# A change to a kernel

A Trainium2 kernel in raw Bass. Each change is traced through the code before it is run; then its result is given, and at the end why.

## The inputs

From the reference program:

~~~python
D_MODEL = 1024
BATCH = 1
SEQ = 1024
DEPTH = 1
MIX_WIDTH = D_MODEL
PLE_DIM = 256
DA_WIDTH = MIX_WIDTH // 2
DA_HEADS = 4
DA_V_DIM = DA_WIDTH // DA_HEADS
DA_HEAD_DIM = DA_V_DIM // 2
ROT_DIM = DA_HEAD_DIM // 4
ROPE_THETA = 500000.0
Q_BLOCK = 128
HG_WIDTH = MIX_WIDTH - DA_WIDTH
HG_HEADS = 4
HG_KEY_DIM = HG_WIDTH // HG_HEADS
HG_VAL_DIM = HG_WIDTH // HG_HEADS
CHUNK = 64
D_FF = 2816
CONV_WIDTH = 3
EPS = 1e-6
IN_SPLIT_SIZES = (
    DA_HEADS * 2 * DA_HEAD_DIM,
    DA_HEADS * 2 * DA_HEAD_DIM,
    DA_HEADS * DA_V_DIM,
    HG_HEADS * HG_KEY_DIM,
    HG_HEADS * HG_KEY_DIM,
    HG_HEADS * HG_KEY_DIM,
    HG_HEADS * HG_VAL_DIM,
    HG_HEADS * HG_VAL_DIM,
)
IN_COLS = sum(IN_SPLIT_SIZES)
IN_SPLIT_POINTS = tuple(int(c) for c in np.cumsum(IN_SPLIT_SIZES)[:-1])
HEAD_DIM = 64
CONV_HEADS = 4
ATTN_HEADS = 8
SGU_HEADS = 4
CONV_W = CONV_HEADS * HEAD_DIM
ATTN_W = ATTN_HEADS * HEAD_DIM
SGU_W = SGU_HEADS * HEAD_DIM
D_MIX = CONV_W + ATTN_W + SGU_W
def setup_inputs(seed=0):
    out = dict(first_inputs(seed))
    for name, value in second_inputs(seed + 1).items():
        if name != "x":
            out[name + "_2"] = value
    return out
def setup_inputs(seed=0):
    import zlib
    import numpy as np
    out = dict(_drawn_inputs(seed))
    spreads = {}
    factors = {'lam_q1': 64.0,
     'hg_lb_gamma': 3.104,
     'ffn_conv_b': 5.149,
     'norm_ple_g': 6.537,
     'q_norm_g_2': 5.144,
     'k_norm_g_2': 7.132,
     'sgu_norm_g_2': 6.376,
     'sgu_b_2': 4.696,
     'norm3_g_2': 36.358}
    for name, (base, spread) in spreads.items():
        noise = np.random.default_rng([zlib.crc32(name.encode()), seed]).standard_normal(out[name].shape)
        drawn = base * np.exp(spread * noise) if base else spread * noise
        out[name] = jnp.asarray(drawn.astype(out[name].dtype))
    for name, factor in factors.items():
        out[name] = (out[name] * factor).astype(out[name].dtype)
    return out
~~~

## The kernel

This version passes the check below. Parts that the changes do not touch are left out, as marked.

~~~python
import itertools
from contextlib import ExitStack
import numpy as np
import concourse.bass as bass
from concourse import mybir
F32 = mybir.dt.float32
F32R = mybir.dt.float32r
I32 = mybir.dt.int32
ALU = mybir.AluOpType
ACT = mybir.ActivationFunctionType
AX_X = mybir.AxisListType.X
P = 128
T = 1024
HALF = 512
KT = 8
FT = 22
FT2 = 32
PT = 2
# ... lines 19 to 22 left out
HEADS = 4
# ... lines 24 to 45 left out
U_DA = 0
U_HG = U_DA + 3 * HEADS
U_OUT = U_HG + 5 * HEADS
U_OUTH = U_OUT + KT
U_PLE = U_OUTH + KT
# ... lines 51 to 54 left out
U_SU = U_CV1 + 3
U_OUT2 = U_SU + 2
U_PLE2 = U_OUT2 + KT
# ... lines 58 to 71 left out
Q_MIX, Q_FFN, Q_PLE, Q_1, Q_2, Q_3 = range(0, 6 * KT, KT)
H_MIX, H_PLE, H_1, H_3 = range(0, 4 * KT, KT)
E_A22, E_S1, E_S3, E_A11, E_S2, E_A12, E_S4 = range(7)
B_OF = ("T4", "T1", "T3", "B11", "T2", "B21", "B22")
BANK = (0, 1, 2, 3, 4, 3, 4)
BANK_FIRST = (0, 4, 1, 6, 5, 6, 5)
PRE = 5
# ... lines 79 to 84 stand in the diff
        self.entry0, self.full0, self.pair0, self.group0 = entry0, full0, pair0, group0
        self.n_pairs = groups * pairs
        self.first_due, self.second_due = DUE[turn]
        self.full = 7 * self.n_pairs + 2 * KT * groups
        self.kinds = []
        for q in range(self.n_pairs):
# ... lines 91 to 100 left out
        self.before = [max([m for m in range(n) if self.slot[m] == self.slot[n]], default=None)
                       for n in range(self.entries)]
    def begins(self, q):
        return q % self.pairs == 0 and q > 0
    def place(self, e):
        return self.slot[e - self.entry0]
# ... lines 107 to 109 left out
    def entry(self, q, i):
        return self.entry0 + self.index["pair", q, i]
    def down_entry(self, g, c):
        return self.entry0 + self.index["down", g, c]
    def emb_entry(self, v, h):
        return self.entry0 + self.index["emb", v, h]
    def done(self, q, i):
        return self.full0 + 7 * q + i + 1 + 2 * KT * self.downs_before(q, i)
    def down_done(self, g, n):
        pairs = 7 * self.pairs * (g + 1) + (PRE if g + 1 < self.groups else 0)
        return self.full0 + pairs + 2 * KT * g + n + 1
# ... lines 121 to 124 left out
def first_loads(ff, q, g=None, c=None):
    before = 0 if ff is FF1 else FF1.n_pairs + 2 * FF1.groups
# ... lines 127 to 129 left out
    groups = 0 if q == 0 else (q - 1) // ff.pairs
    return before + q + 1 + 2 * groups
DUE = ((E_S3, E_A11), (E_A22, E_S1))
FF1 = Plan(0, G1, 2, 0, 0, 0, 0, (1, 3, 0, 2), (2, 3, 0, 1), 19)
FF2 = Plan(1, G2, 1, FF1.entries, FF1.full, FF1.n_pairs, G1, (0, 2, 1, 3), (0, 1, 2, 3), 13)
# ... lines 135 to 137 left out
def half_no(u, hf):
    return 2 * u + hf + 1
# ... lines 140 to 142 left out
def filling(u0, n, slots, nk=KT, first=0, end=None):
# ... lines 144 to 183 left out
def bass_two_blocks(nc, io):
    ctx = ExitStack()
    with ctx:
        def at(name, cols, off, dt=F32, parts=P):
            shape = [parts, *cols] if isinstance(cols, tuple) else [parts, cols]
            return nc.alloc_sbuf_tensor_at(name, shape, dt, offset=SBUF_BASE + off)
        def sem(name):
            return ctx.enter_context(nc.semaphore(name))
        KB = 1024
        a_hi = at("a_hi", (KT, T), 0, F32R)
# ... lines 194 to 198 left out
        w_raw = at("w_raw", (2, T), 160 * KB)
        w_hi = at("w_hi", (2, T), 168 * KB, F32R)
        w_lo = at("w_lo", (2, T), 176 * KB, F32R)
        rstd = at("rstd", T, 184 * KB)
        TMP = 188 * KB
        pad_a = at("pad_a", (2, 1032), TMP)
        sq = at("sq", (2, 1032), TMP)
        c_buf = at("c_buf", T, TMP + 8256)
        ss = at("ss", T, TMP + 8256 + 4096)
# ... lines 208 to 221 left out
        S0 = 64 * KB
        xpart = [at(f"part{k}", T, (16 + 4 * k if k < 4 else 32 + 4 * k) * KB) for k in range(KT)]
# ... lines 224 to 281 left out
        gv = at("gv", (2, T), S0 + 20 * KB)
        gu = at("gu", (2, T), TMP)
        gvt = at("gvt", (2, KT, P), S0 + 48 * KB)
# ... lines 285 to 293 stand in the diff
        fsq2 = at("fsq2", (2, T), S0 + 8 * KB)
        fss = at("fss", (2, T), S0 + 48 * KB)
        class Operands:
            def __init__(self, name, places, hidden):
                self.comb = [[at(f"{name}_comb{n}{j}", (4, HALF), pl[n] * KB, F32R) for n in range(2)]
                             for j, pl in enumerate(places)]
                self.stage = [at(f"{name}_stage{j}", (4, HALF), pl[1] * KB) for j, pl in enumerate(places)]
                self.lower = [[at(f"{name}_lower{n}{j}", T, pl[2 + n] * KB, F32R) for n in range(2)]
                              for j, pl in enumerate(places)]
                self.first = [[at(f"{name}_first{n}{j}", HALF, pl[4 + n] * KB, F32R) for n in range(2)]
                              for j, pl in enumerate(places)]
                self.hidden = [[at(f"{name}_hid{n}{t}", T, hidden[n][t] * KB, F32R) for t in range(NB)]
                               for n in range(2)]
            def block(self, name, j, low):
                if name == "B11":
                    return self.first[j][low][:, :]
                if name in ("B21", "B22"):
# ... lines 311 to 320 stand in the diff
        pad = at("pad", 1032, TMP)
        uv = at("uv", (2, HALF), TMP + 4128)
        uv_row = uv[:, :, :].rearrange("p a b -> p (a b)")
        conv = at("conv", T, TMP + 8256 + 4096)
        def ring(tile, r):
            return tile[:, r // 2, r % 2 * HALF:(r % 2 + 1) * HALF]
# ... lines 327 to 333 left out
        w_in = [sem(f"w_in{s}") for s in range(2)]
        w_hi_done = sem("w_hi_done")
        w_split = sem("w_split")
        acc_full = sem("acc_full")
        acc_free = sem("acc_free")
        x_in = [sem(f"x_in{k}") for k in range(KT)]
        x_out = sem("x_out")
        out_done = sem("out_done")
        h_hi = sem("h_hi")
        h_lo = sem("h_lo")
        sq_ready = sem("sq_ready")
        ss_ready = sem("ss_ready")
# ... lines 346 to 419 left out
        e_hi_done = sem("e_hi_done")
        e_lo = sem("e_lo")
        f_full = sem("f_full")
# ... lines 423 to 427 left out
        t_lo = sem("t_lo")
# ... lines 429 to 431 left out
        hid_ready = sem("hid_ready")
        hid_sq = sem("hid_sq")
        hid_hi = sem("hid_hi")
        hid_lo = sem("hid_lo")
        f_hi = sem("f_hi")
        f_lo = sem("f_lo")
        p_in = sem("p_in")
        p_hi = sem("p_hi")
        p_lo = sem("p_lo")
        pg_sig = sem("pg_sig")
        lam_ready = sem("lam_ready")
        g_ready = sem("g_ready")
        ho_mm = sem("ho_mm")
# ... lines 445 to 457 left out
        def _(sp_):
# ... lines 459 to 509 left out
            def weights(name, u0, n, cols=(T, T), first=0, skip=0):
                src = io[name]
                def load(i, s, u):
                    sp_.wait_ge(w_split, u - 1)
                    sp_.dma_start(w_raw[:, s, 0:cols[s]],
                                  src[bass.ds(2 * i + s + skip, 1), :, 0:cols[s]].rearrange("u p n -> (u p) n")
                                  ).then_inc(w_in[s], 16)
# ... lines 517 to 534 stand in the diff
                elif i == 0:
                    sp_.wait_ge(s_ready, 4 * (n - 1) + 3)
                elif i == 1:
                    sp_.wait_ge(s_ready, 4 * (n - 1) + 4)
                elif i == 2:
                    sp_.wait_ge(e_lo, ff.entry(q - 1, E_S3) + 1)
                else:
                    sp_.wait_ge(e_lo, ff.entry(q - 1, E_A22) + 1)
# ... lines 543 to 548 stand in the diff
                if c == 0 and ff.group0 + g:
                    sp_.wait_ge(e_lo, (ff.down_entry(g - 1, 2) if g else FF1.down_entry(G1 - 1, 2)) + 1)
                elif c == 1 and last and ff.begins(q):
                    sp_.wait_ge(e_lo, ff.down_entry(g - 1, 3) + 1)
                elif c == 1:
                    sp_.wait_ge(s_ready, 4 * (ff.pair0 + q) + 3)
                elif c >= 2:
                    sp_.wait_ge(e_lo, ff.down_entry(g, c - 2) + 1)
                src = io[name][g, :, c * HALF:(c + 1) * HALF]
                if c % 2:
                    sp_.dma_start(quarter[0], src).then_inc(quarter_in[0], 16)
                else:
                    sp_.dma_start(chunk[:, :], src).then_inc(chunk_in, 16)
            def load_emb(ff, name, v, h):
                if v:
                    sp_.wait_ge(e_lo, ff.emb_entry(0, h) + 1)
                elif h:
                    sp_.wait_ge(e_lo, ff.entry(ff.n_pairs - 1, E_A22) + 1)
                    sp_.wait_ge(s_ready, 4 * (ff.pair0 + ff.n_pairs - 1) + 1)
                else:
                    sp_.wait_ge(e_lo, ff.entry(ff.n_pairs - 1, E_S3) + 1)
# ... lines 570 to 579 stand in the diff
                    if ff.begins(q):
                        load_chunk(ff, second, g - 1, 0)
                    if q + 1 < ff.n_pairs:
                        load_quarter(ff, first, q + 1, 3)
                        load_quarter(ff, first, q + 1, 2)
# ... lines 585 to 598 stand in the diff
                    load_emb(ff, emb_name, 1, h)
                for u in range(u0, u0 + 2):
                    sp_.wait_ge(e_lo, (ff.emb_entry(1, 1) if u > u0 else ff.down_entry(ff.groups - 1, 3)) + 1)
                    sp_.dma_start(w_raw[:, u % 2, :], io[emb_name][NE + u - u0]).then_inc(w_in[u % 2], 16)
            feed_forward_weights(FF1, "w_gu", "w_dn", "p", "w_ple", U_PLE)
            weights("w_ple", U_PLE, KT, first=1, skip=NE)
# ... lines 605 to 610 left out
        def _(pool):
# ... lines 612 to 618 left out
            def split(u0, n, cols=(T, T)):
# ... lines 620 to 640 left out
                else:
                    with pool.Fori(0, n // 2, 1) as i:
                        for s in range(2):
                            one_unit(u0 + 2 * i + s, s, u0 // 2 + i, False)
            def sums_of_squares(q, k):
                pool.wait_ge(sq_ready, q + k + 1)
                if k:
                    pool.wait_ge(ss_ready, q + k)
# ... lines 649 to 675 stand in the diff
                        pool.wait_ge(quarter_in[i], 16 * (n + 2 * ff.turn + 1))
# ... lines 677 to 722 stand in the diff
            mm = nc.tensor.matmul
            def k_step(u, hf, k, s, hi, lo, nk, bank=None, free=None):
                bank = hf if bank is None else bank
                if k == 0 and hf == 0:
                    pe.wait_ge(w_split, u + 1)
                if k == 0 and free is not None:
                    pe.wait_ge(acc_free, free)
                elif k == 0 and bank == hf and not (isinstance(u, int) and half_no(u, hf) <= 2):
                    pe.wait_ge(acc_free, half_no(u, hf) - 2)
                cols = slice(hf * HALF, hf * HALF + HALF)
                wh, wl = w_hi[:, s, k * P:(k + 1) * P], w_lo[:, s, k * P:(k + 1) * P]
# ... lines 734 to 756 left out
            def gated_half(u, hf, k):
# ... lines 758 to 762 left out
                cols = slice(hf * HALF, hf * HALF + HALF)
                wh, wl = w_hi[:, u % 2, k * P:(k + 1) * P], w_lo[:, u % 2, k * P:(k + 1) * P]
# ... lines 765 to 798 left out
            def product_step(ff, of, q, i, j, bank, start, stop, done):
                r = ff.place(ff.entry(q, i))
                w = slice(j * P, (j + 1) * P)
                wh, wl = ring(w_hi, r)[:, w], ring(w_lo, r)[:, w]
                hi, lo = of.block(B_OF[i], j, 0), of.block(B_OF[i], j, 1)
                mm(ps[:, bank, :], wh, hi, start=start, stop=False, skip_group_check=True)
                mm(ps[:, bank, :], wh, lo, start=False, stop=False, skip_group_check=True)
                last = mm(ps[:, bank, :], wl, hi, start=False, stop=stop, skip_group_check=True)
                if done:
                    last.then_inc(f_full, 1)
# ... lines 809 to 823 left out
            def downward(ff, of, g):
                for c in range(4):
                    r = ff.place(ff.down_entry(g, c))
                    pe.wait_ge(e_lo, ff.down_entry(g, c) + 1)
                    for t in range(2):
                        for hf in range(2):
# ... lines 830 to 833 left out
                            cols = slice(hf * HALF, (hf + 1) * HALF)
                            for k in range(NB):
# ... lines 836 to 838 left out
                                wh, wl = ring(w_hi, r)[:, w], ring(w_lo, r)[:, w]
# ... lines 840 to 843 left out
                            last.then_inc(f_full, 1)
            def embed(ff, v):
                n = ff.pair0 + ff.n_pairs - 1
                for h in range(2):
                    r = ff.place(ff.emb_entry(v, h))
                    pe.wait_ge(e_lo, ff.emb_entry(v, h) + 1)
                    for t in range(2):
                        for hf in range(2):
# ... lines 852 to 854 left out
                            else:
                                pe.wait_ge(f_read, 7 * n + 5)
                            if e == KT:
# ... lines 858 to 883 stand in the diff
                product(ff, of, 0, 5)
                pe.wait_ge(acc_free, half_no(u_last, 1))
                st_bcast(n_stat, 1, 2)
                product(ff, of, 0, 6)
                for q in range(1, ff.n_pairs):
                    for i in range(7):
                        if i == PRE and ff.begins(q):
                            downward(ff, of, q // ff.pairs - 1)
                        product(ff, of, q, i)
                embed(ff, 0)
                downward(ff, of, ff.groups - 1)
                embed(ff, 1)
# ... lines 896 to 1257 left out
        def _(dve):
# ... lines 1259 to 1266 left out
            def col(name, j=0, n=1):
                return vec[:, bass.ds(VEC[name] + j, n)]
# ... lines 1269 to 1282 left out
            def prep(q, k, gain, xk, h):
                dve.wait_ge(h_hi, h + k + 1)
                stt(a_lo[:, k, :], xk, gain, a_hi[:, k, :].bitcast(F32), ALU.mult,
                    ALU.subtract).then_inc(h_lo, 1)
                dve.wait_ge(sq_ready, q + k + 1)
                if q + k:
                    dve.wait_ge(ss_ready, q + k)
                tt(ss[:, :], ss[:, :], sq[:, k % 2, 0:T], ALU.add).then_inc(ss_ready, 1)
# ... lines 1291 to 1396 left out
            def low(h, t, m):
                dve.wait_ge(qk_high, 4 * h + 2 * (1 - t) + m + 1)
                r, o = slice(64 * m, 64 * m + 64), slice(64 * (1 - m), 64 * (1 - m) + 64)
                hi = (dkk if t else dqs)[h % 2][m][r, :].bitcast(F32)
                ins = tt(dkl[h % 2][r, :] if t else dqs[h % 2][m][o, :], dq[h % 2][r, t, :], hi, ALU.subtract)
                if m:
                    ins.then_inc(qk_low, 1)
# ... lines 1404 to 1470 left out
            for h in range(HEADS):
# ... lines 1472 to 1482 left out
                def decay_pairs(l):
                    src, first = decays(l)
# ... lines 1485 to 1517 left out
                def decay(l, g):
                    hs, n = 1 << l, HALF >> (l + 1)
                    src, first = decays(l)
# ... lines 1521 to 1590 left out
            def staged(of, jj, gain):
# ... lines 1592 to 1599 left out
                stt(t4, b[:, 0:HALF], g4, t2, ALU.mult, ALU.subtract).then_inc(t_stage, 1)
            def lows(of, which, jj, gain):
                k, k4 = jj, jj + KPAIR
                t0 = 3 * (KPAIR * which + jj)
                dve.wait_ge(t_hi, t0 + 1)
                stt(of.first[jj][1][:, :], x[:, k, 0:HALF], col(gain, k), of.first[jj][0][:, :].bitcast(F32),
                    ALU.mult, ALU.subtract).then_inc(t_lo, 1)
                dve.wait_ge(t_hi, t0 + 2)
                stt(of.lower[jj][1][:, :], x[:, k4, :], col(gain, k4), of.lower[jj][0][:, :].bitcast(F32),
                    ALU.mult, ALU.subtract).then_inc(t_lo, 1)
# ... lines 1610 to 1615 stand in the diff
                    step(stt(x[:, k, :], x[:, k, :], col("final", k), rstd[:, :], ALU.mult, ALU.mult))
                nc.vector.memset(ss[:, :], 0.0).then_inc(ss_zero, 1)
                dve.wait_ge(xf_ready, 2)
# ... lines 1619 to 1626 stand in the diff
                    elif n in (1, 3):
                        staged(of, n // 2, gain)
                    elif n == 5:
                        dve.wait_ge(b_free, 1)
                        staged(of, 2, gain)
# ... lines 1632 to 1637 stand in the diff
                dve.wait_ge(f_full, ff.down_done(g, n))
                tt(x[:, u, c], ps[:, 5 + (2 * KT * (ff.group0 + g) + n) % 3, :], x[:, u, c],
                   ALU.add).then_inc(x_add, 1)
            def last_down(ff, h, gain):
                g = ff.groups - 1
                def low(k):
                    dve.wait_ge(h_hi, h + k + 1)
                    stt(a_lo[:, k, :], x[:, k, :], col(gain, k), a_hi[:, k, :].bitcast(F32), ALU.mult,
                        ALU.subtract).then_inc(h_lo, 1)
                dve.wait_ge(hid_lo, NB * (ff.group0 + g) + NB)
                nc.vector.memset(ss[:, :], 0.0).then_inc(ss_zero, 1)
# ... lines 1649 to 1672 left out
            def hidden_low(of, n, k, src):
                dve.wait_ge(hid_hi, n + 1)
                tt(of.hidden[1][k][:, :], src, of.hidden[0][k][:, :].bitcast(F32), ALU.subtract).then_inc(hid_lo, 1)
# ... lines 1676 to 1681 left out
            nc.vector.memset(ss[:, :], 0.0).then_inc(ss_zero, 1)
            for n in range(KT):
                k = KORD[n]
                dve.wait_ge(acc_free, half_no(U_OUT + n, 1))
                add_to_x(U_OUTH + n, k, xpart[n], 2 * (n % 2))
                dve.wait_ge(acc_free, half_no(U_OUTH + n, 1))
                if n % 2:
                    staged(of1, n // 2, "norm_ffn")
# ... lines 1690 to 1695 stand in the diff
            def gated_tile(q):
                n = 7 * q
                bk = BANK if q else BANK_FIRST
                gate = pad[:, 1:T + 1]
                some = adds(FF1, q)
# ... lines 1701 to 1791 left out
            def weights(p, n, hh):
                _, _, w, masked = SEGS[n]
                s = NSEG * p + n
                a = sa[:, 2 * (s % 2) + hh, 0:w]
                dve.wait_ge(sa_done, 2 * s + hh + 1)
                if masked:
                    step(tt(a[:, w - P:w], a[:, w - P:w], ctri[:, :], ALU.mult))
                dve.wait_ge(scanned, 2 * s + hh + 1)
                if s >= 2:
                    dve.wait_ge(sw_tr, 2 * (s - 2) + hh + 1)
                top = T if masked else T - SEGS[n - 1][2]
                tt(sw[:, 2 * (s % 2) + hh, 0:w], a, srem[:, hh, top - w + 1:top + 1],
                   ALU.mult).then_inc(sw_ready, 1)
# ... lines 1805 to 1906 left out
        def _(act):
            def av(out, in_, f, **kw):
                return nc.scalar.activation(out, in_, f, **kw)
# ... lines 1910 to 1917 left out
            def col(name, j=0, n=1):
                return vec[:, VEC[name] + j:VEC[name] + j + n]
            def dcol(name, j=0, n=1):
                return der[:, DER[name] + j:DER[name] + j + n]
            def prep(q, k, gain, xk):
                av(a_hi[:, k, :], xk, ACT.Copy, scale=gain).then_inc(h_hi, 1)
                if q + k >= 2:
                    act.wait_ge(ss_ready, q + k - 1)
                av(sq[:, k % 2, 0:T], xk, ACT.Square).then_inc(sq_ready, 1)
# ... lines 1927 to 2041 left out
            for h in range(HEADS):
# ... lines 2043 to 2077 left out
                act.wait_ge(acc_free, half_no(u + 4, 1))
                av(hg[:, :], hg[:, :], ACT.Silu).then_inc(silu_done, 1)
                act.wait_ge(ho_mm, h + 1)
                av(mix[:, HEADS + h, :], banks(6), ACT.Copy).then_inc(ho_out, 1)
                act.wait_ge(ho_out, h + 1)
                av(hkd_flat, mix[:, HEADS + h, :], ACT.Square).then_inc(o_sq, 1)
            st_sqrt(N_HG + HEADS - 1, 8)
            def rounded(first, last, m):
                act.wait_ge(mix_ready, m)
                for k in range(first, last):
                    av(b_hi[:, k, :], mix[:, k, :], ACT.Copy).then_inc(f_hi, 1)
            def load_x(source):
# ... lines 2090 to 2098 stand in the diff
                    act.wait_ge(ss_ready, q + n - 1)
                av(sq[:, n % 2, 0:T], x[:, KORD[n], :], ACT.Square).then_inc(sq_ready, 1)
            def highs(of, jj, gain):
                av(of.first[jj][0][:, :], x[:, jj, 0:HALF], ACT.Copy, scale=col(gain, jj)).then_inc(t_hi, 1)
                av(of.lower[jj][0][:, :], x[:, jj + KPAIR, :], ACT.Copy, scale=col(gain, jj + KPAIR)).then_inc(t_hi, 1)
            def output_weights_high(u, cols):
                act.wait_ge(w_split, u)
                act.wait_ge(w_in[u % 2], 16 * (u // 2 + 1))
                act.wait_ge(acc_full, half_no(u - 2, 1))
                av(w_hi[:, u % 2, 0:cols], w_raw[:, u % 2, 0:cols], ACT.Copy).then_inc(w_hi_done, 1)
# ... lines 2109 to 2118 stand in the diff
                av(emb[k][:, hf * HALF:(hf + 1) * HALF], ps[:, 2 * (e // KT) + e % 3, :], ACT.Copy).then_inc(e_out, 1)
            def entry_high(ff, e):
                if e >= ff.entry0 + ff.entries:
# ... lines 2122 to 2124 left out
                if before is not None:
                    held, a, b = ff.kinds[before]
                    if held == "pair":
                        act.wait_ge(f_full, ff.done(a, b))
                    elif held == "down":
                        act.wait_ge(f_full, ff.down_done(a, 4 * b + 3))
# ... lines 2131 to 2133 left out
                if kind == "emb":
                    act.wait_ge(quarter_in[2 + i], 16 * ff.emb_loads(q))
                    src = quarter[2 + i]
                elif kind == "down" and i % 2:
                    act.wait_ge(quarter_in[0], 16 * first_loads(ff, None, q, i))
                    src = quarter[0]
                elif kind == "down":
                    act.wait_ge(chunk_in, 16 * (2 * (ff.group0 + q) + i // 2 + 1))
                    src = chunk[:, :]
                elif i == E_A11:
                    act.wait_ge(quarter_in[0], 16 * first_loads(ff, q))
                    src = quarter[0]
                elif i == E_A12:
                    act.wait_ge(quarter_in[1], 16 * (n + 1))
                    src = quarter[1]
                elif i == E_A22:
                    act.wait_ge(quarter_in[3], 16 * (n + 2 * ff.turn + 1))
                    src = quarter[3]
                elif i == E_S3:
                    act.wait_ge(s_ready, 4 * n + 2)
                    src = quarter[2]
                else:
                    act.wait_ge(s_ready, 4 * n + {E_S1: 1, E_S2: 3, E_S4: 4}[i])
                    src = asum[:, :]
# ... lines 2158 to 2174 left out
            def squared_high(q, k):
                n = FF1.n_pairs + NB * q + k
                src = uv_row if k else pad[:, 0:T]
                act.wait_ge(hid_ready, n + 1)
                av(src, src, ACT.Square).then_inc(hid_sq, 1)
                act.wait_ge(hid_sq, NB * q + k + 1)
                av(of2.hidden[0][k][:, :], src, ACT.Copy).then_inc(hid_hi, 1)
            def feed_forward(ff, first_part, second_part, n_stat):
                for q in range(ff.n_pairs):
                    for i in range(7):
                        if i == PRE and ff.begins(q):
                            for c in range(4):
                                entry_high(ff, ff.down_entry(q // ff.pairs - 1, c) + 4)
                        if q and i == ff.first_due:
                            first_part(q - 1)
                        if q and i == ff.second_due:
# ... lines 2191 to 2198 stand in the diff
                        if q == 0 and i == E_A12:
                            keep_rstd(n_stat + 1, 2)
            def last_down(ff, q, gain, u0):
                e = ff.down_entry(ff.groups - 1, 0)
# ... lines 2203 to 2214 stand in the diff
                av(w_hi[:, 1, :], w_raw[:, 1, :], ACT.Copy).then_inc(w_hi_done, 1)
            output_weights_high(U_OUTH, HALF)
            mix_high(KT - 1, mg_hi[3][:, :])
            output_weights_high(U_OUTH + 1, HALF)
# ... lines 2219 to 2239 stand in the diff
            leave_embedding(0, 1)
            gelu(n_last)
            leave_embedding(0, 2)
            leave_embedding(0, 3)
            entry_high(FF1, FF1.down_entry(G1 - 1, 2))
# ... lines 2245 to 2383 left out
            entry_high(FF2, FF2.entry0 + 1)
            highs(of2, 2, "norm2")
            combined_high(of2, 1, 2)
            act.wait_ge(acc_full, half_no(U_OUT2 + KT - 1, 1))
            entry_high(FF2, FF2.entry0 + 2)
# ... lines 2389 to 2397 stand in the diff
            leave_embedding(1, 0)
            leave_embedding(1, 1)
            squared_high(n_last, 1)
            for n in range(2, KT):
                leave_embedding(1, n)
# ... lines 2403 to 2432 left out
def kernel(**inputs):
# ... lines 2434 to 2440 left out
    def cols(a, n):
# ... lines 2442 to 2449 left out
    vecs = {
# ... lines 2451 to 2454 left out
        "qn": cols(np.tile(v["q_norm_g_2"][0], 2), 1), "kn": cols(np.tile(v["k_norm_g_2"][0], 2), 1),
# ... lines 2456 to 2469 left out
    arrays["w_mix"] = tiles(v["w_in"][0], order)
    kord = list(KORD)
    arrays["w_out"] = np.concatenate([tiles(v["w_out"][0][:HALF], kord), tiles(v["w_out"][0][HALF:], kord)], 0)
# ... lines 2473 to 2494 left out
    io = {k: nc.dram_tensor(f"in_{k}", a.shape, mybir.dt.from_np(a.dtype), kind="ExternalInput").ap()
          for k, a in arrays.items()}
    io["out"] = nc.dram_tensor("out_x", (P, KT, T), F32, kind="ExternalOutput").ap()
# ... lines 2498 to 2501 left out
~~~

## The check

Each version is built for the chip and then run in the instruction-level simulator with its race detector on. The run must end, and the outputs must be finite and agree with the reference within bounds. A version can fail by a data race, a semaphore race, a deadlock, NaN or inf, wrong values, a read of memory that it has not written, or a refusal by the build. The simulator fills memory that was never written with NaN and refuses most reads of bytes that still belong to an earlier tile.

## Change 1, to the kernel above

~~~diff
--- before.py
+++ after.py
@@ -79,6 +79,7 @@
 COMB = {"T4": 0, "T1": 1, "T3": 2, "T2": 3}
 KORD = (0, 4, 1, 5, 2, 6, 3, 7)
 KPAIR = KT // 2
+SQ_POOL = (4, 6)
 class Plan:
     def __init__(self, turn, groups, pairs, entry0, full0, pair0, group0, order, late_order, switch):
         self.turn, self.groups, self.pairs = turn, groups, pairs
@@ -285,9 +286,9 @@
         gw = at("gw", (4, P), S0 + 32 * KB)
         gb = at("gb", (2, P), S0 + 34 * KB)
         gmask = at("gmask", P, S0 + 35 * KB)
-        p_raw = at("p_raw", (PT, T), S0 + 32 * KB)
+        p_raw = [at(f"p_raw{k}", T, S0 + o * KB) for k, o in enumerate((32, 56))]
         e_hi = at("e_hi", (PT, T), S0 + 40 * KB, F32R)
-        e_lo_ = at("e_lo_", (PT, T), S0 + 32 * KB, F32R)
+        e_lo_ = [at(f"e_lo_{k}", T, S0 + o * KB, F32R) for k, o in enumerate((32, 56))]
         emb = [at(f"emb{k}", T, S0 + 4 * k * KB) for k in range(KT)]
         fsq = at("fsq", (2, T), S0 + 40 * KB)
         rstd_f = at("rstd_f", T, S0 + 60 * KB)
@@ -311,10 +312,10 @@
                     c = HALF * (name == "B22")
                     return self.lower[j][low][:, c:c + HALF]
                 return self.comb[j][low][:, COMB[name], :]
-        of1 = Operands("fa", ((0, 8, 32, 36, 40, 42), (16, 24, 76, 44, 84, 86), (48, 104, 120, 92, 124, 126),
+        of1 = Operands("fa", ((0, 8, 32, 36, 40, 42), (120, 24, 76, 44, 84, 86), (48, 104, 16, 92, 20, 22),
                               (56, 96, 64, 68, 72, 74)), ((88, 80), (112, 116)))
-        of2 = Operands("fb", ((0, 8, 16, 20, 24, 26), (28, 36, 44, 48, 52, 54), (56, 64, 72, 76, 96, 98),
-                              (104, 120, 80, 84, 100, 102)), ((88, 92), (112, 116)))
+        of2 = Operands("fb", ((0, 8, 16, 20, 24, 26), (28, 36, 44, 48, 52, 54), (56, 96, 72, 76, 64, 66),
+                              (104, 120, 80, 84, 68, 70)), ((88, 92), (112, 116)))
         quarter = [w_raw[:, i // 2, i % 2 * HALF:(i % 2 + 1) * HALF] for i in range(4)]
         chunk = at("chunk", HALF, TMP + 8256 + 2048)
         asum = at("asum", HALF, TMP + 8256)
@@ -517,18 +518,11 @@
                 with sp_.Fori(first, n // 2, 1) as i:
                     for s in range(2):
                         load(i, s, u0 + 2 * i + s)
-            weights("w_mix", U_DA, U_OUT, first=(3 * HEADS + 4) // 2)
-            for k in range(2 * KT):
-                u = U_OUT + k
-                sp_.wait_ge(w_split, u - 1)
-                sp_.dma_start(w_raw[:, u % 2, 0:HALF], io["w_out"][k]).then_inc(w_in[u % 2], 16)
-                if k == 1:
-                    sp_.wait_ge(acc_full, half_no(U_OUT - 1, 1))
-                    for j in range(KT):
-                        sp_.dma_start(xpart[j][:, :], io["x"][:, KORD[j], :]).then_inc(x_in[j], 16)
             def load_quarter(ff, name, q, i):
                 n = ff.pair0 + q
-                if q == 0:
+                if q == 0 and i % 2 and ff.turn == 0:
+                    sp_.wait_ge(w_split, U_OUT)
+                elif q == 0:
                     sp_.wait_ge(w_split, (U_PLE, U_PLE2)[ff.turn] - 1 + i // 2)
                 elif i == 0 and ff.begins(q - 1):
                     sp_.wait_ge(e_lo, ff.down_entry((q - 1) // ff.pairs - 1, 3) + 1)
@@ -543,6 +537,17 @@
                     sp_.wait_ge(s_ready, 4 * (n - 1) + 1)
                 sp_.dma_start(quarter[i], io[name][2 * q + i // 2, :, i % 2 * HALF:(i % 2 + 1) * HALF]
                               ).then_inc(quarter_in[i], 16)
+            weights("w_mix", U_DA, U_OUT, first=(3 * HEADS + 4) // 2)
+            for k in range(2 * KT):
+                u = U_OUT + k
+                sp_.wait_ge(w_split, u - 1)
+                sp_.dma_start(w_raw[:, u % 2, 0:HALF], io["w_out"][k]).then_inc(w_in[u % 2], 16)
+                if k == 1:
+                    sp_.wait_ge(acc_full, half_no(U_OUT - 1, 1))
+                    for j in range(KT):
+                        sp_.dma_start(xpart[j][:, :], io["x"][:, KORD[j], :]).then_inc(x_in[j], 16)
+                    load_quarter(FF1, "w_gu", 0, 3)
+                    load_quarter(FF1, "w_gu", 0, 1)
             def load_chunk(ff, name, g, c):
                 last = g + 1 == ff.groups
                 q = ff.n_pairs - 1 if last else ff.pairs * (g + 1)
@@ -570,10 +575,10 @@
                 sp_.dma_start(quarter[2 + h], io[name][v, :, h * HALF:(h + 1) * HALF]
                               ).then_inc(quarter_in[2 + h], 16)
             def load_p(ff, name, k):
-                sp_.wait_ge(f_full, ff.done(ff.n_pairs - 1, 3 + k))
-                sp_.dma_start(p_raw[:, k, :], io[name][:, k, :]).then_inc(p_in, 16)
+                sp_.wait_ge(f_full, ff.done(ff.n_pairs - 1, E_S1))
+                sp_.dma_start(p_raw[k][:, :], io[name][:, k, :]).then_inc(p_in, 16)
             def feed_forward_weights(ff, first, second, p_name, emb_name, u0):
-                for i in range(4):
+                for i in (range(0, 4) if ff.turn else (0, 2)):
                     load_quarter(ff, first, 0, i)
                 for q in range(ff.n_pairs):
                     g = q // ff.pairs
@@ -585,14 +590,14 @@
                     else:
                         load_emb(ff, emb_name, 0, 1)
                         load_emb(ff, emb_name, 0, 0)
+                        load_p(ff, p_name, 0)
+                        load_p(ff, p_name, 1)
                     if ff.begins(q):
                         for c in range(1, 4):
                             load_chunk(ff, second, g - 1, c)
                     if q + 1 < ff.n_pairs:
                         load_quarter(ff, first, q + 1, 0)
                         load_quarter(ff, first, q + 1, 1)
-                load_p(ff, p_name, 0)
-                load_p(ff, p_name, 1)
                 for c in range(4):
                     load_chunk(ff, second, ff.groups - 1, c)
                 for h in range(2):
@@ -649,27 +654,33 @@
                 else:
                     pool.wait_ge(ss_zero, {Q_FFN: 1, Q_PLE: 2, Q_2: 3, Q_3: 4}[q])
                 nc.gpsimd.tensor_tensor(ss[:, :], ss[:, :], sq[:, k % 2, 0:T], ALU.add).then_inc(ss_ready, 1)
-            def lows_and_sums(u0, cols, q):
+            def lows_and_sums(ff, u0, cols, q):
                 for u in range(u0, u0 + KT):
                     s = u % 2
                     pool.wait_ge(w_hi_done, u + 1)
                     nc.gpsimd.tensor_tensor(w_lo[:, s, 0:cols], w_raw[:, s, 0:cols],
                                             w_hi[:, s, 0:cols].bitcast(F32), ALU.subtract).then_inc(w_split, 1)
-                    if u >= u0 + 2:
+                    if ff.turn == 0 and u == u0 + 4:
+                        low(ff, ff.entry(0, E_A22), quarter[3])
+                    if u0 + 2 <= u < u0 + 2 + SQ_POOL[ff.turn]:
                         sums_of_squares(q, u - u0 - 2)
-            def feed_forward(ff, q0, q1, u0):
+            def low(ff, e, src):
+                r = ff.place(e)
+                pool.wait_ge(e_hi_done, e + 1)
+                nc.gpsimd.tensor_tensor(ring(w_lo, r), src, ring(w_hi, r).bitcast(F32),
+                                        ALU.subtract).then_inc(e_lo, 1)
+            def feed_forward(ff, q1, u0):
                 tt = nc.gpsimd.tensor_tensor
-                def low(e, src):
-                    r = ff.place(e)
-                    pool.wait_ge(e_hi_done, e + 1)
-                    tt(ring(w_lo, r), src, ring(w_hi, r).bitcast(F32), ALU.subtract).then_inc(e_lo, 1)
                 def unit_low(u):
                     pool.wait_ge(w_hi_done, u + 1)
                     tt(w_lo[:, u % 2, :], w_raw[:, u % 2, :], w_hi[:, u % 2, :].bitcast(F32),
                        ALU.subtract).then_inc(w_split, 1)
+                def embedding_low(k):
+                    pool.wait_ge(p_hi, 2 * ff.turn + k + 1)
+                    tt(e_lo_[k][:, :], p_raw[k][:, :], e_hi[:, k, :].bitcast(F32), ALU.subtract).then_inc(p_lo, 1)
                 def chunk_lows(g):
                     for c in range(4):
-                        low(ff.down_entry(g, c), quarter[0] if c % 2 else chunk[:, :])
+                        low(ff, ff.down_entry(g, c), quarter[0] if c % 2 else chunk[:, :])
                 for q in range(ff.n_pairs):
                     n = ff.pair0 + q
                     for i in (3, 2):
@@ -677,46 +688,42 @@
                     if n:
                         pool.wait_ge(e_lo, (ff.entry(q - 1, E_S4) if q else FF1.entry(FF1.n_pairs - 1, E_S4)) + 1)
                     tt(asum[:, :], quarter[2], quarter[3], ALU.add).then_inc(s_ready, 1)
-                    low(ff.entry(q, E_A22), quarter[3])
+                    if q or ff.turn:
+                        low(ff, ff.entry(q, E_A22), quarter[3])
                     pool.wait_ge(quarter_in[0], 16 * first_loads(ff, q))
                     pool.wait_ge(s_ready, 4 * n + 1)
                     tt(quarter[2], quarter[0], quarter[2], ALU.subtract).then_inc(s_ready, 1)
-                    low(ff.entry(q, E_S1), asum[:, :])
-                    if q == 0:
-                        sums_of_squares(q0, KT - 2)
-                    low(ff.entry(q, E_S3), quarter[2])
-                    low(ff.entry(q, E_A11), quarter[0])
+                    low(ff, ff.entry(q, E_S1), asum[:, :])
+                    low(ff, ff.entry(q, E_S3), quarter[2])
+                    low(ff, ff.entry(q, E_A11), quarter[0])
                     pool.wait_ge(e_lo, ff.entry(q, E_S1) + 1)
                     tt(asum[:, :], asum[:, :], quarter[0], ALU.subtract).then_inc(s_ready, 1)
-                    if q == 0:
-                        sums_of_squares(q0, KT - 1)
-                    low(ff.entry(q, E_S2), asum[:, :])
+                    low(ff, ff.entry(q, E_S2), asum[:, :])
                     if ff.begins(q):
                         chunk_lows(q // ff.pairs - 1)
-                    low(ff.entry(q, E_A12), quarter[1])
+                    low(ff, ff.entry(q, E_A12), quarter[1])
                     pool.wait_ge(e_lo, ff.entry(q, E_S2) + 1)
                     tt(asum[:, :], quarter[1], asum[:, :], ALU.subtract).then_inc(s_ready, 1)
-                    low(ff.entry(q, E_S4), asum[:, :])
-                low(ff.emb_entry(0, 0), quarter[2])
-                low(ff.emb_entry(0, 1), quarter[3])
-                for k in range(PT):
-                    pool.wait_ge(p_hi, 2 * ff.turn + k + 1)
-                    tt(e_lo_[:, k, :], p_raw[:, k, :], e_hi[:, k, :].bitcast(F32), ALU.subtract).then_inc(p_lo, 1)
+                    low(ff, ff.entry(q, E_S4), asum[:, :])
+                low(ff, ff.emb_entry(0, 0), quarter[2])
+                embedding_low(0)
+                low(ff, ff.emb_entry(0, 1), quarter[3])
+                embedding_low(1)
                 chunk_lows(ff.groups - 1)
                 for k in range(KT):
                     if k in (0, 2):
-                        low(ff.emb_entry(1, k // 2), quarter[2 + k // 2])
+                        low(ff, ff.emb_entry(1, k // 2), quarter[2 + k // 2])
                     if k == 6:
                         unit_low(u0)
                     sums_of_squares(q1, k)
                 unit_low(u0 + 1)
             split(U_DA, 6)
             split(U_OUT, KT, (HALF, HALF))
-            lows_and_sums(U_OUTH, HALF, Q_FFN)
-            feed_forward(FF1, Q_FFN, Q_PLE, U_PLE)
+            lows_and_sums(FF1, U_OUTH, HALF, Q_FFN)
+            feed_forward(FF1, Q_PLE, U_PLE)
             split(U_PLE + 2, U_OUT2 - U_PLE - 2)
-            lows_and_sums(U_OUT2, T, Q_2)
-            feed_forward(FF2, Q_2, Q_3, U_PLE2)
+            lows_and_sums(FF2, U_OUT2, T, Q_2)
+            feed_forward(FF2, Q_3, U_PLE2)
             split(U_PLE2 + 2, KT - 2)
         @block.tensor
         def _(pe):
@@ -858,26 +865,30 @@
                                 pe.wait_ge(f_read, 7 * n + 7)
                             c = slice(hf * HALF, (hf + 1) * HALF)
                             out = ps[:, 2 * v + e % 3, :]
+                            w = [slice((PT * t + k) * P, (PT * t + k + 1) * P) for k in range(PT)]
+                            for k in range(PT):
+                                if e == 0:
+                                    pe.wait_ge(p_hi, 2 * ff.turn + k + 1)
+                                mm(out, ring(w_lo, r)[:, w[k]], e_hi[:, k, c], start=(k == 0), stop=False)
+                                mm(out, ring(w_hi, r)[:, w[k]], e_hi[:, k, c], start=False, stop=False)
                             for k in range(PT):
                                 if e == 0:
                                     pe.wait_ge(p_lo, 2 * ff.turn + k + 1)
-                                w = slice((PT * t + k) * P, (PT * t + k + 1) * P)
-                                wh, wl = ring(w_hi, r)[:, w], ring(w_lo, r)[:, w]
-                                mm(out, wh, e_hi[:, k, c], start=(k == 0), stop=False)
-                                mm(out, wh, e_lo_[:, k, c], start=False, stop=False)
-                                last = mm(out, wl, e_hi[:, k, c], start=False, stop=(k == PT - 1))
+                                last = mm(out, ring(w_hi, r)[:, w[k]], e_lo_[k][:, c], start=False,
+                                          stop=(k == PT - 1))
                             last.then_inc(e_mm, 1)
             def feed_forward(ff, of, u_last, n_stat, ss_count):
                 t0 = 3 * KPAIR * ff.turn
-                for j in range(KPAIR):
-                    for i in range(4):
-                        if j == 0:
-                            pe.wait_ge(e_lo, ff.entry(0, i) + 1)
-                            if i in (0, 2):
-                                pe.wait_ge(acc_free, half_no(u_last - 1, i // 2))
+                for i in range(4):
+                    pe.wait_ge(e_lo, ff.entry(0, i) + 1)
+                    if i in (0, 2):
+                        pe.wait_ge(acc_free, half_no(u_last - 1, i // 2))
+                    for j in range(KPAIR - 1):
                         pe.wait_ge(t_lo, t0 + 3 * j + 3)
-                        product_step(ff, of, 0, i, j, BANK_FIRST[i], j == 0, j == KPAIR - 1 and i != 3,
-                                     j == KPAIR - 1)
+                        product_step(ff, of, 0, i, j, BANK_FIRST[i], j == 0, False, False)
+                pe.wait_ge(t_lo, t0 + 3 * KPAIR)
+                for i in range(4):
+                    product_step(ff, of, 0, i, KPAIR - 1, BANK_FIRST[i], False, i != 3, True)
                 product(ff, of, 0, 4)
                 pe.wait_ge(ss_ready, ss_count)
                 st_sums(ss, one, 1)
@@ -1610,6 +1621,11 @@
                 dve.wait_ge(t_hi, t0 + 3)
                 tt(of.comb[jj][1][:, :, :], of.stage[jj][:, :, :], of.comb[jj][0][:, :, :].bitcast(F32),
                    ALU.subtract).then_inc(t_lo, 1)
+            def late_sums(turn, q):
+                for n in range(SQ_POOL[turn], KT):
+                    dve.wait_ge(sq_ready, q + n + 1)
+                    dve.wait_ge(ss_ready, q + n)
+                    tt(ss[:, :], ss[:, :], sq[:, n % 2, 0:T], ALU.add).then_inc(ss_ready, 1)
             def out_projection(u0, turn, of, gain):
                 def scaled(k):
                     dve.wait_ge(x_in[k], 16 * turn)
@@ -1619,8 +1635,11 @@
                 scaled(KORD[0])
                 for n in range(KT):
                     add_to_x(u0 + n, KORD[n], bank=2 if n in (1, KT - 1) else 0)
-                    if n + 1 < KT:
+                    if n < 5:
                         scaled(KORD[n + 1])
+                    elif n == 5:
+                        scaled(KORD[6])
+                        scaled(KORD[7])
                     dve.wait_ge(acc_free, half_no(u0 + n, 1))
                     if n in (2, 4):
                         lows(of, 1, n // 2 - 1, gain)
@@ -1632,6 +1651,7 @@
                         lows(of, 1, 2, gain)
                 staged(of, 3, gain)
                 lows(of, 1, 3, gain)
+                late_sums(1, Q_2)
             def add_down(ff, g, n):
                 u, hf = n // 2, n % 2
                 c = slice(hf * HALF, (hf + 1) * HALF)
@@ -1690,6 +1710,7 @@
                 elif n:
                     lows(of1, 0, n // 2 - 1, "norm_ffn")
             lows(of1, 0, KPAIR - 1, "norm_ffn")
+            late_sums(0, Q_FFN)
             st_inverse(N_FFN, 8, 1.0 / T)
             for at_ in (0, T + 1):
                 step(nc.vector.memset(pad[:, at_:at_ + 1], 0.0))
@@ -2090,9 +2111,13 @@
                 for k in range(KT):
                     act.wait_ge(f_lo, F_MIX2 + k + 1)
                     act.dma_start(x[:, k, :], source[:, k, :]).then_inc(x_in[k], 16)
-            def prep_due(ff, q, gain, k):
+            def prep_due(ff, q, gain, k, between=None):
                 act.wait_ge(x_add, 2 * KT * (ff.group0 + ff.groups - 1) + 2 * k + 2)
-                prep(q, k, col(gain, k), x[:, k, :])
+                av(a_hi[:, k, :], x[:, k, :], ACT.Copy, scale=col(gain, k)).then_inc(h_hi, 1)
+                if between:
+                    between()
+                act.wait_ge(ss_ready, q + k - 1)
+                av(sq[:, k % 2, 0:T], x[:, k, :], ACT.Square).then_inc(sq_ready, 1)
             def square_of(q, n, u):
                 act.wait_ge(acc_free, half_no(u, 1))
                 if n >= 2:
@@ -2109,10 +2134,9 @@
             def combined_high(of, which, jj):
                 act.wait_ge(t_stage, KPAIR * which + jj + 1)
                 av(of.comb[jj][0][:, :, :], of.stage[jj][:, :, :], ACT.Copy).then_inc(t_hi, 1)
-            def round_embedding(turn):
-                for k in range(PT):
-                    act.wait_ge(p_in, 16 * (2 * turn + k + 1))
-                    av(e_hi[:, k, :], p_raw[:, k, :], ACT.Copy).then_inc(p_hi, 1)
+            def round_embedding(turn, k):
+                act.wait_ge(p_in, 16 * (2 * turn + k + 1))
+                av(e_hi[:, k, :], p_raw[k][:, :], ACT.Copy).then_inc(p_hi, 1)
             def leave_embedding(turn, e):
                 k, hf = e // 2, e % 2
                 act.wait_ge(e_mm, 2 * KT * turn + e + 1)
@@ -2191,8 +2215,8 @@
                             second_part(q - 1)
                         if i == (E_S2 if q else E_S1):
                             copy_first(ff, q)
-                        if q + 1 == ff.n_pairs and i == E_S4:
-                            round_embedding(ff.turn)
+                        if q + 1 == ff.n_pairs and i in (E_S2, E_A12):
+                            round_embedding(ff.turn, i - E_S2)
                         entry_high(ff, ff.entry(q, i) + 4)
                         if q == 0 and i == E_S2:
                             st_sqrt(n_stat, 8)
@@ -2203,12 +2227,12 @@
                 for k in range(KT):
                     if k in (1, 3):
                         entry_high(ff, e + 4 + k // 2)
-                    if k == KT - 1:
-                        act.wait_ge(w_in[0], 16 * (u0 // 2 + 1))
-                        act.wait_ge(f_full, ff.down_done(ff.groups - 1, 2 * KT - 1))
-                        av(w_hi[:, 0, :], w_raw[:, 0, :], ACT.Copy).then_inc(w_hi_done, 1)
-                    prep_due(ff, q, gain, k)
-                for n in range(KT, 2 * KT):
+                    prep_due(ff, q, gain, k, (lambda: leave_embedding(ff.turn, KT)) if k == KT - 1 else None)
+                leave_embedding(ff.turn, KT + 1)
+                act.wait_ge(w_in[0], 16 * (u0 // 2 + 1))
+                act.wait_ge(f_full, ff.down_done(ff.groups - 1, 2 * KT - 1))
+                av(w_hi[:, 0, :], w_raw[:, 0, :], ACT.Copy).then_inc(w_hi_done, 1)
+                for n in range(KT + 2, 2 * KT):
                     leave_embedding(ff.turn, n)
                 act.wait_ge(w_in[1], 16 * (u0 // 2 + 1))
                 act.wait_ge(e_mm, ff.emb_done(1, 1))
@@ -2219,21 +2243,20 @@
             for n in range(KT):
                 if n + 2 < KT:
                     output_weights_high(U_OUTH + n + 2, HALF)
-                if n % 2 == 0:
+                act.wait_ge(acc_free, half_no(U_OUTH + n, 1))
+                if n % 2:
+                    highs(of1, n // 2, "norm_ffn")
+                elif n:
+                    combined_high(of1, 0, n // 2 - 1)
+                if n < SQ_POOL[0]:
                     square_of(Q_FFN, n, U_OUTH + n)
-                    if n:
-                        combined_high(of1, 0, n // 2 - 1)
-                else:
-                    act.wait_ge(acc_free, half_no(U_OUTH + n, 1))
-                    highs(of1, n // 2, "norm_ffn")
-                    if n == KT - 1:
-                        entry_high(FF1, 2)
-                        entry_high(FF1, 3)
-                        combined_high(of1, 0, KPAIR - 1)
-                    square_of(Q_FFN, n, U_OUTH + n)
-                if n == KT - 2:
-                    entry_high(FF1, 0)
-                    entry_high(FF1, 1)
+                if n in (2, 6):
+                    entry_high(FF1, n // 4)
+            entry_high(FF1, 2)
+            entry_high(FF1, 3)
+            combined_high(of1, 0, KPAIR - 1)
+            for n in range(SQ_POOL[0], KT):
+                square_of(Q_FFN, n, U_OUTH + n)
             feed_forward(FF1, gelu, gated_high, N_FFN)
             n_last = FF1.n_pairs - 1
             leave_embedding(0, 0)
@@ -2389,9 +2412,9 @@
             entry_high(FF2, FF2.entry0 + 3)
             act.wait_ge(acc_free, half_no(U_OUT2 + KT - 1, 1))
             highs(of2, 3, "norm2")
-            square_of(Q_2, KT - 2, U_OUT2 + KT - 2)
             combined_high(of2, 1, 3)
-            square_of(Q_2, KT - 1, U_OUT2 + KT - 1)
+            for n in range(SQ_POOL[1], KT):
+                square_of(Q_2, n, U_OUT2 + n)
             n_last = FF2.n_pairs - 1
             feed_forward(FF2, lambda q: squared_high(q, 0), lambda q: squared_high(q, 1), N_2)
             squared_high(n_last, 0)
~~~

### Trace

1. Hunks in order.
- `SQ_POOL = (4, 6)`: how many square sums stay on Pool.
- `p_raw`, `e_lo_` become lists at S0+32 and S0+56 KB, that is 96 and 120 KB.
- `of1`, `of2` places are moved.
- SP: the `w_mix`/`w_out` loads move below `load_quarter`; FF1 quarters 3 and 1 load early behind `w_split >= U_OUT`.
- `load_p` waits `f_full >= ff.done(n_pairs-1, E_S1)` for both k; both still increment `p_in`; both calls move up into the last pair.
- Pool: the first E_A22 low moves into `lows_and_sums`; `embedding_low` is interleaved; late sums leave.
- PE: `embed` matmuls are reordered, with new `p_hi` waits; pair 0 runs i outer, j inner, with j = 3 last.
- DVE: `late_sums` is new; `scaled(KORD[7])` moves to n = 5.
- ACT: `prep` is inlined into `prep_due`; `round_embedding(turn, k)` is called at E_S2 and E_A12; `last_down` and the squares are reordered.

2. Places, in KB. comb and stage take 8, lower 4, first 2.
- `of1`: j0 0-16, 32-44; j1 120-128, 24-32, 76-80, 44-48, 84-88; j2 48-56, 104-112, 16-24, 92-96; j3 56-76, 96-104; hidden 80-84, 88-92, 112-120. All disjoint.
- `of2`: 0-56 for j0, j1; j2 56-66, 66-68, 72-80, 96-104; j3 68-72, 80-88, 104-112, 120-128; hidden 88-96, 112-120. All disjoint.
- `xpart[0]`, `xpart[1]` sit at 16-24, under `lower[2][0]` and `first[2]` of `of1`. ACT writes `lower[2][0]` and `first[2][0]` at n = 5 behind `acc_free >= half_no(U_OUTH + 5, 1)`, after DVE's adds for n = 0, 1; `first[2][1]` is written by DVE's own `lows` at n = 6. Ordered.
- What occupies 120-128 before `comb[1][0]` is declared in left-out lines.

3. Are the bytes under `p_raw` free when it loads? `p_raw[0]` is 96-100, `p_raw[1]` is 120-124.
- In `of1`, 96-104 is `comb[3][1]` and 120-128 is `comb[1][0]`. In `of2`, 96-104 is `comb[2][1]` and 120-128 is `comb[3][0]`.
- `comb` has shape (4, HALF), 2 KB a slice, so the first 4 KB are T4 and T1 by `COMB`.
- `B_OF` uses T4 at i = 0 and T1 at i = 1, so `done(last, E_S1)` covers the last PE readers.
- T3 and T2 (100-104, 124-128) are read at i = 2 and 4 and are not touched by the loads. This suspicion closes on the `f_full` wait.

4. `e_hi` at 104-112 is `comb[2][1]` (`of1`) or `comb[3][1]` (`of2`), all four slices, last read by product i = 4.
- `e_hi[:, 0, :]` is 104-108, T4 and T1. It is written at i = E_S2 after a `p_in` wait, which follows `done(last, E_S1)`.
- `e_hi[:, 1, :]` is 108-112, T3 and T2. It is written at i = E_A12 (`i - E_S2` = 1), before that trip's `entry_high`.
- The latest earlier `entry_high` is at i = 4, for entry(q, 4) + 4, which is the second embedding entry. It waits `f_full` for the slot's former holder. With four slots in plain rotation that holder is entry(q, 4), which would give `done(q, 4)`.
- The slot table depends on `late_order` and `switch` in left-out lines 91-100, so this access stays unconfirmed.

5. The semaphore `p_in`, turn 0, starting at 0.
- SP runs `load_p(ff, p_name, 0)` and then `load_p(ff, p_name, 1)`. Each waits `f_full >= ff.done(ff.n_pairs - 1, E_S1)`, now the same value, so the second wait passes at once.
- Before the change the waits were `done(last, 3)` and `done(last, 4)`, and ACT read only at E_S4. Now two DMAs of [128, 1024] fp32 are issued back to back, both `.then_inc(p_in, 16)`.
- ACT runs `act.wait_ge(p_in, 16 * (2 * turn + k + 1))`: 16 for k = 0, 32 for k = 1; 48 and 64 in turn 1.
- Does 16 mean that `p_raw[0]` has landed? The Trainium skill, "DMA: Bandwidth & Descriptors", states that each DMA engine adds 1 on its own completion, that completion is not FIFO per issuing engine, and that with two DMAs in flight on one semaphore the later one's increments can fill the count before the earlier has landed.
- So eight engines finishing both their shares give 16 while the other eight have not written `p_raw[0]`.
- Is anything between the two issues? No SP wait on `p_in` or `p_hi` stands between them. The old code had no such wait either, but a full seven-step product separated the issue times by one `f_full` count. That was spacing in time, and it is now gone.
- ACT reaches the wait for 16 at i = E_S2 and holds no other ordering to the first DMA. The wait can be met by different increments, and `av(e_hi[:, 0, :], p_raw[0]...)` follows it directly. This is a semaphore race, and both transfers are in flight together on every schedule.

6. Early quarters. Quarters 1 and 3 are columns HALF:T of `w_raw` slots 0 and 1.
- `w_split >= U_OUT` means units up to 31 are split; units 30 and 31 are the last full-width readers.
- The `w_out` loads, `output_weights_high` and the lows use `0:HALF` only. Disjoint.
- Counts on `quarter_in[1]` and `[3]` are unchanged, one load for q = 0.

7. Early E_A22 low. ACT issues `entry_high(FF1, 0)` at n = 2 and entry 1 at n = 6.
- `FF1.order` starts (1, 3), and `ring` puts odd r in columns HALF:T, clear of the `0:HALF` units in flight.
- Pool waits `e_hi_done >= 1` at u0 + 4. ACT's n = 2 trip needs `w_split >= U_OUTH + 4`, given by Pool at u0 + 3, and `ss_ready >= q + 1` for square 2, given at u0 + 2. No cycle.
- Entry 1 needs `s_ready >= 1`, which Pool gives after `lows_and_sums`. That loop needs `w_hi_done` for u0 + 7, issued by ACT at n = 5, before the n = 6 wait.

8. Sums of squares.
- Turn 0: Pool sums k = 0..3 at u0 + 2..5 and DVE `late_sums` does 4..7. Each add waits `sq_ready >= q + n + 1` and `ss_ready >= q + n` (for n = 0 `ss_zero` instead), eight increments in all.
- ACT issues `combined_high(of1, 0, 3)` before squares 4..7, so DVE's last `lows` does not wait behind them.
- Turn 1 splits 0..5 and 6..7 in the same way.
- `prep_due` waits `q + k - 1`, as `prep` did for q + k >= 2.

9. PE.
- Pair 0 opens banks 0, 4, 1, 6 with `j == 0`, each a separate bank, and closes them at j = 3 with four `f_full` increments in order i = 0..3.
- `embed` starts its group on the first matmul and stops on the last. `e_hi` is read after `p_hi`, `e_lo_[k]` after `p_lo`.
- `embedding_low(k)` writes over the bytes of `p_raw[k]` after `p_hi`, so ACT's read is complete.

10. `last_down`. `leave_embedding(turn, KT)` waits `e_mm`, which needs `embed(ff, 1)`. That needs entries e + 4 and e + 5, issued by ACT at k = 1 and 3, and Pool's lows at k = 0 and 2, before sum 7. No cycle shows. The `w_hi[:, 0, :]` copy keeps both of its waits.

11. Weighing. Places, counts and wait chains close where printed. The write to `e_hi[:, 1, :]` rests on unseen slot lines and comes after the k = 0 round in any case. The shared `p_in` with two back-to-back DMAs is met first, at `round_embedding(0, 0)`. One doubt remains: the earlier version shared `p_in` as well. The expected result is a semaphore race on `p_in`.

Verdict before the run: it fails with a semaphore race (chance of passing: 30 in 100).

### Result

The version failed with a semaphore race.

~~~text
SemaphoreRace: Activation (I-23975) waits for semaphore $217 p_in >= 16, which can be met by SP (I-694) (incremented it to 16) and also by SP (I-696) (incremented it to 32): on hardware the wait may pass after either.
~~~

## Trying a fix

Step 5 finds it: `p_in` reaches 16 and 32 through SP's two `load_p` transfers, unordered because the second does not wait for the first's completion. A repair can order the second after the first's full count; a wait in `load_p` does so without another semaphore.

~~~diff
--- before.py
+++ after.py
@@ -577,4 +577,6 @@
             def load_p(ff, name, k):
                 sp_.wait_ge(f_full, ff.done(ff.n_pairs - 1, E_S1))
+                if k:
+                    sp_.wait_ge(p_in, 16 * (2 * ff.turn + 1))
                 sp_.dma_start(p_raw[k][:, :], io[name][:, k, :]).then_inc(p_in, 16)
             def feed_forward_weights(ff, first, second, p_name, emb_name, u0):
~~~

The second transfer's increments now follow those that ACT counts for 16, or 48 in turn 1, so each wait has one meaning. SP waits only for its own issued transfer, which needs nothing later, so no deadlock arises and no count changes. The remaining risk is a fault that this one hid, chiefly the write of `e_hi[:, 1, :]` over `comb` at E_A12, which rests on left-out slot lines. A pass is more likely than not. Chance of passing: 76 in 100.

The patched version passed the check.

The patched version passed, so the check accepts the order that the added wait gives; it was not run on a chip. The patch cures the fault but adds more order than needed. The two loads fill separate buffers, yet the second is issued only after the first has landed, and SP's later loads queue behind that wait. The overlap of the two loads is given up. A semaphore per buffer, in `load_p` and `round_embedding`, would keep it.

## Why change 1 failed

The rule is in the Trainium skill, "DMA: Bandwidth & Descriptors": each engine adds its own 1, and with two DMAs in flight on one semaphore the later one's increments can fill the count. A chip can be harmed: ACT may round stale bytes into `e_hi[:, 0, :]`.

Before the change the loads waited `done(..., 3 + k)`, one product apart. That spaces the issues, but no printed wait orders the second after the first's completion or after ACT's wait for 16.

The trace in hindsight. The trace's verdict was right. Step 5 decided it.

False steps:
- Step 3, "120-128 is `comb[3][0]`" in `of2`: places (104, 120) make it `comb[3][1]`.
- Step 4, "`comb[3][1]` (`of2`)" at 104-112: it is `comb[3][0]`.
- Step 4, "The latest earlier `entry_high` is at i = 4": this holds in `FF1` only. In `FF2` `pairs` is 1, so with `G2` above 1 (its value is not printed) the last pair begins a group, and ACT's `PRE` block issues four `entry_high` calls at i = 5 before the round.
- Step 5, "a full seven-step product": one product, i = 4, lay between `done(last, 3)` and `done(last, 4)`.
- Step 9, "closes them at j = 3": `stop` is `i != 3`, so bank 6 stays open.

Step 4 rested on left-out slot and index lines; step 2 left the earlier holder of 120-128 open. The patched version keeps both accesses, so the check accepts them; that settles nothing for the chip. Why the earlier shared `p_in` drew no report stays open.

To carry over. When a change moves DMA issues or makes their waits equal, list the DMAs that share a completion semaphore and test whether a wait that counts only some of them can also be met by increments of an uncounted one. One semaphore per buffer in flight makes the count name its transfer; a wait for the first transfer's full count before the second is issued does so too, at the cost of their overlap. Issuing the second only after the consumer's wait has passed is also safe.
